# A change to a kernel

A Trainium2 kernel in Tile. Each change is traced through the code before it is run; then its result is given, and at the end why.

## The inputs

From the reference program:

~~~python
D_MODEL = 1024
BATCH = 1
SEQ = 256
DEPTH = 2
CTX_LEN = 256
GRID_W = 64
ROPE_DIM = 32
ROPE_BASE = 10000.0
DA_HEADS = 6
DA_QK = ROPE_DIM
DA_V = 2 * DA_QK
NA_HEADS = 6
NA_DIM = 64
NA_KH = 8
NA_KW = 16
MLA_HEADS = 4
MLA_Q_RANK = 256
MLA_KV_RANK = 128
MLA_NOPE = 64
MLA_ROPE = ROPE_DIM
MLA_V = 64
MIX_WIDTH = DA_HEADS * DA_V + NA_HEADS * NA_DIM + MLA_HEADS * MLA_V
SPLITS = (DA_HEADS * 2 * DA_QK, DA_HEADS * 2 * DA_QK, DA_HEADS * DA_V,
          NA_HEADS * NA_DIM, NA_HEADS * NA_DIM, NA_HEADS * NA_DIM,
          MLA_Q_RANK, MLA_KV_RANK, MLA_ROPE)
W_IN_COLS = sum(SPLITS)
SPLIT_POINTS = tuple(int(v) for v in np.cumsum(SPLITS)[:-1])
DA_SCALE = DA_QK ** -0.5
NA_SCALE = NA_DIM ** -0.5
MLA_SCALE = (MLA_NOPE + MLA_ROPE) ** -0.5
D_FF = 2816
CONV_W = 3
Q_BLOCK = 128
LN_EPS = 1e-6
NEG_INF = -1e30
DEEPNORM_ALPHA = (2 * DEPTH) ** 0.25
DEEPNORM_BETA = (8 * DEPTH) ** -0.25
kernel_name = "hybrid_diffmla_natten_convffn_dit"
~~~

The reference program's inputs, by name, type and shape:

~~~text
x: float32 [1, 256, 1024]
c: float32 [1, 1024]
ctx: float32 [1, 256, 1024]
c_ctx: float32 [1024]
w_ada: float32 [2, 1024, 6144]
b_ada: float32 [2, 6144]
w_in: float32 [2, 1024, 2720]
lam_q1: float32 [2, 32]
lam_k1: float32 [2, 32]
lam_q2: float32 [2, 32]
lam_k2: float32 [2, 32]
diff_norm_w: float32 [2, 64]
na_rpb: float32 [2, 6, 15, 31]
mla_q_norm_w: float32 [2, 256]
mla_kv_norm_w: float32 [2, 128]
w_uq: float32 [2, 256, 384]
w_ukv: float32 [2, 128, 512]
w_out: float32 [2, 1024, 1024]
ln1_g: float32 [2, 1024]
ln1_b: float32 [2, 1024]
w_up: float32 [2, 1024, 5632]
conv_w: float32 [2, 3, 5632]
conv_b: float32 [2, 5632]
w_down: float32 [2, 2816, 1024]
ln2_g: float32 [2, 1024]
ln2_b: float32 [2, 1024]
~~~

## The kernel

This version passes the check below. Parts that the changes do not touch are left out, as marked.

~~~python
import math
from contextlib import ExitStack
import numpy as np
import concourse.bass as bass
import concourse.tile as tile
from concourse import mybir
F32 = mybir.dt.float32
F32R = mybir.dt.float32r
AF = mybir.ActivationFunctionType
ALU = mybir.AluOpType
AX = mybir.AxisListType
PSUM = bass.MemoryType.PSUM
L = 2
D = 1024
KD = 8
SEQ = 256
GRID_W = 64
D_FF = 2816
NFF = 22
HA, HB, HC = 6, 6, 4
EPS = 1e-6
ALPHA = (2 * L) ** 0.25
A_SCALE = 32 ** -0.5
B_SCALE = 64 ** -0.5
C_SCALE = 96 ** -0.5
NEG = -1e30
CTX, LAT = slice(0, 256), slice(256, 512)
ROT = [16 * (i // 16) + (i % 16 + 8) % 16 for i in range(32)]
CORE = (("qf",), ("vm",), ("sq",), ("pT",), ("rpb",), ("p1",), ("rot",),
        ("cosk", "sink", "bones", "ones", "m01", "mneg"), ("st", "stq", "stk"), ("p0",), ("vt",))
ORDERS = ("v0 ck cq v1 mk aq0 mq ak1 bq2 C1 ak0 aq1 C0 aq2 A0 bk1 ak2 A1 bk2 bq1 f A2 bk0 bq0 v2 B2 B0 W3 B1 W0 W1",
          "cq v0 ck mq aq1 v1 aq2 mk ak0 ak1 C0 aq0 C1 ak2 f A1 bq0 bk1 A0 bk0 bk2 bq1 A2 bq2 v2 B0 B1 W3 W1 B2 W0")
EARLY = (0, 4)
PF = 2
DP = (2, 1)
RX = 8
XB = (2, 2, 2, 3)
HMB = (2, 2, 3, 2)
PRE = ((0, 1),)
EF = (12, 13, 14)
NMOD = (1, 0, 5, 1, 5)
DEFER = ((2, 4), (1, 3))
class Slices:
    def __init__(self, ap):
        self.ap = ap
    def tile(self, shape, dt, tag=None, name=None, bufs=1):
        o = {"ac0": 0, "ac1": 1024, "bada": 2048}[tag]
        return self.ap[:, o:o + shape[1]]
class Pools:
    def __init__(self, groups):
        self.groups = groups
    def tile(self, shape, dt, tag=None, name=None, bufs=1):
        key = tag or name
        for pl, keys in self.groups:
            if key in keys:
                return pl.tile(shape, dt, tag=key, name=name, bufs=bufs)
        raise KeyError(key)
def build(nc, tc, st, I, out):
    P = 128
    def pool(stack, name, side="left"):
        return stack.enter_context(tc.tile_pool(name=name, bufs=1, side=side, reuse_waits="tile"))
    const = pool(st, "const")
    sm = st.enter_context(tc.tile_pool(name="sm", bufs=8))
    wp = pool(st, "wp")
    tmp = pool(st, "tmp")
    h1 = pool(st, "h1")
    ps = st.enter_context(tc.tile_pool(name="ps", bufs=1, space=PSUM))
    dp = st.enter_context(tc.tile_pool(name="dp", bufs=1, space=bass.MemoryType.DRAM))
    V, S, G, T = nc.vector, nc.scalar, nc.gpsimd, nc.tensor
    def bank(tag, bufs):
        return ps.tile([P, 512], F32, tag=tag, name=tag, bufs=bufs)
    def acc():
        return bank("acc", 3)
    def adap():
        return bank("ada", 1)
    def scp():
        return bank("sc", 2)
    def tpp():
        return bank("tp", 2)
    def load(dst, src):
        nc.sync.dma_start(out=dst, in_=src)
    def wraw(n):
        return wp.tile([P, n], F32, tag="raw", name="raw", bufs=4)
    def wsplit(src, n, pl=None, tag="", bufs=3, gate=None, ring=False):
        raw = pl.tile([P, n], F32, tag="raw" + tag, name="raw", bufs=1) if pl and bufs == 1 and not ring else wraw(n)
        load(raw, src)
        if gate is not None:
            r3 = raw.rearrange("p (k c) -> p k c", k=2)
            G.tensor_tensor(r3, r3, gate.unsqueeze(1).to_broadcast([P, 2, 512]), ALU.mult)
        pl = pl or wp
        hi = pl.tile([P, n], F32R, tag="whi" + tag, name="whi", bufs=bufs)
        lo = pl.tile([P, n], F32R, tag="wlo" + tag, name="wlo", bufs=bufs)
        S.copy(hi, raw)
        V.tensor_tensor(lo, raw, hi.bitcast(F32), ALU.subtract)
        return hi, lo
    def split_from(src, hi, lo):
        S.copy(hi, src)
        V.tensor_tensor(lo, src, hi.bitcast(F32), ALU.subtract)
    def split_scaled(src, hi, lo, scale):
        S.mul(hi, src, scale)
        V.scalar_tensor_tensor(lo, src, scale, hi.bitcast(F32), ALU.mult, ALU.subtract)
    def mm3(o, lh, ll, rh, rl, first, last):
        T.matmul(o, lhsT=lh, rhs=rh, start=first, stop=False)
        T.matmul(o, lhsT=lh, rhs=rl, start=False, stop=False)
        return T.matmul(o, lhsT=ll, rhs=rh, start=False, stop=last).ins
    def f_mm(po, w, k0, ks, c, first, last):
        for k in ks:
            r = mm3(po[:, c], w[0][:, k - k0, :], w[1][:, k - k0, :], hT["hi"][:, k, c], hT["lo"][:, k, c],
                    first and k == ks[0], last and k == ks[-1])
        return r
    def v_mm(po, w, ks, pr, e, first, last):
        tok = slice(256 * pr + 128 * e, 256 * pr + 128 * e + 128)
        for k in ks:
            hi, lo = w[k // 4]
            r = mm3(po[:, 256 * e:256 * e + 256], hT["hi"][:, k, tok], hT["lo"][:, k, tok],
                    hi[:, k % 4, :], lo[:, k % 4, :], first and k == ks[0], last and k == ks[-1])
        return r
    def kview(w, k):
        return [a.rearrange("p (k c) -> p k c", k=k) for a in w]
    LO, HI = list(range(4)), list(range(4, KD))
    early = {}
    cT = const.tile([P, KD, 2], F32, name="cT")
    load(cT, I["cT"])
    ident = const.tile([P, P], F32, name="ident")
    load(ident, I["ident"])
    scT = const.tile([P, KD, 32], F32, name="scT")
# ... lines 127 to 130 left out
    mhalf = const.tile([P, 1], F32, name="mhalf")
    V.memset(mhalf, -0.5)
    epsc = const.tile([P, 1], F32, name="epsc")
    V.memset(epsc, EPS)
    K = {}
    def load_consts():
        K["nrm"] = const.tile([P, L, 4], F32, name="nrm")
        load(K["nrm"], I["nrm"])
        K["lamv"] = const.tile([P, L, 4, 32], F32, name="lamv")
        load(K["lamv"].rearrange("p l a b -> p (l a b)"), I["lamv"].partition_broadcast(P))
    def load_tables(ap):
        for n, w in (("cosk", 256), ("sink", 256),
                     ("bones", 128), ("ones", 128), ("m01", 64), ("mneg", 64)):
            K[n] = ap.tile([P, w], F32, name=n)
            load(K[n], I[n])
    ROUNDS = {"e0": (0, 128), "e1": (256, 128), "a0": (0, 256), "a1": (512, 256), "b": (2048, 512), "c": (4096, 256), "d": (5120, 256)}
    adaT = {}
    garow = {}
    def ada_w(l, r, k, h):
        c0 = ROUNDS[r][0]
        if K.get("start"):
            raw = K["start"].tile([P, 1024], F32, tag="rawx", name="rawx", bufs=RX)
# ... lines 153 to 167 left out
    def ada_vec(l, r, ap, conds):
        w = ROUNDS[r][1]
        nh = w // 256
        po = None
        for h in range(nh):
            ac = [ap.tile([P, 1024], F32, tag=f"ac{c}", name="ac", bufs=1) for c in conds]
            for k in range(KD):
# ... lines 175 to 181 left out
                yield
            po = po or tpp()
            for c in conds:
                for j in range(4 // nh):
# ... lines 186 to 188 left out
        ada_fin(l, r, po, ap, ("bada", "ac0", 1024))
    def ada(l, r):
        w = ROUNDS[r][1]
        po = adap()
        nh = max(w // 256, 1)
        nk = 2 if r[0] == "e" else 1
# ... lines 195 to 205 left out
    def ada_fin(l, r, po, pl, tags=("bada", "adarow", 512)):
        w = ROUNDS[r][1]
        bt = pl.tile([P, 512], F32, tag=tags[0], name="bada", bufs=1)[:, 0:w]
        load(bt, I["b_ada_" + r][l])
        row = pl.tile([P, tags[2]], F32, tag=tags[1], name="adarow", bufs=1)[:, 0:w]
        V.tensor_tensor(row, po[:, 0:w], bt, ALU.add)
        ni = w // 128
        if r != "d":
# ... lines 214 to 216 left out
            at = const.tile([P, 2, 4, ni], F32, tag="adaT" + r, name="adaT" + r, bufs=2)
# ... lines 218 to 223 left out
        if r in "bd":
            scr = dp.tile([2, D], F32, tag="scr" + r, name="scr", bufs=2)
# ... lines 226 to 229 left out
    def pump(n):
        while n and pend:
            try:
                next(pend[0])
                n -= 1
            except StopIteration:
                pend.pop(0)
    def flush():
        while pend:
            pump(1)
    def shift_scale(l, ffn, k, c):
        def col(r, j, i):
            return adaT[l, r][:, c, j, i:i + 1]
        if not ffn and l == 0 and k < 4:
            return col(f"e{k // 2}", k % 2, 0), col(f"e{k // 2}", 2 + k % 2, 0)
        if not ffn:
            r = f"a{k // 4}"
            return col(r, k % 4 // 2, k % 2), col(r, 2 + k % 4 // 2, k % 2)
        return col("b", 2 + k // 4, k % 4), col("c", k // 2, k % 2)
    def gate_row(l, r, cond, j, slot):
        t = tmp.tile([P, 512], F32, tag=("bada", "adarow")[slot], name="gate", bufs=1)
        load(t, garow[l, r][cond, 512 * j:512 * j + 512].partition_broadcast(P))
        return t
    def lnrow(pl, name, l):
        t = pl.tile([P, D], F32, tag=name, name=name, bufs=1)
        load(t, I[name][l].partition_broadcast(P))
        return t
    hT = {"last": silu_c}
    def half_stats(src, j, sb=None):
        sb = sb or sm.tile([P, 2, 6], F32, tag="bn", name="bn")
        V.bn_stats(sb[:, j, :], src[:, 512 * j:512 * j + 512])
        return sb
    def stats(src, sb=None):
        sb = half_stats(src, 1, sb or half_stats(src, 0))
        mv = sm.tile([P, 4], F32, tag="mv", name="mv")
        V.bn_aggr(mv[:, 0:2], sb)
        V.tensor_scalar_add(mv[:, 2:3], mv[:, 1:2], EPS)
        rs = sm.tile([P, 2], F32, tag="rs", name="rs")
        hT["pow"] = G.tensor_tensor(rs[:, 0:1], mv[:, 2:3], mhalf, ALU.pow).ins
        return mv, rs
    def centred(src, sums, pl, jt):
        junk = pl.tile([P, 512], F32, tag=jt, name="junk", bufs=1 + (jt == "xn")).bitcast(mybir.dt.bfloat16)
        mv = sm.tile([P, 4], F32, tag="mv", name="mv")
        hT["nm"] = V.tensor_scalar(mv[:, 0:1], sums[0], sums[1], -1.0 / D, ALU.add, ALU.mult).ins
        hT["ac"] = S.activation(junk, src, AF.Square, bias=mv[:, 0:1], accum_out=mv[:, 1:2]).ins
        V.tensor_scalar(mv[:, 2:3], mv[:, 1:2], 1.0 / D, EPS, ALU.mult, ALU.add)
        rs = sm.tile([P, 2], F32, tag="rs", name="rs")
        hT["pow"] = G.tensor_tensor(rs[:, 0:1], mv[:, 2:3], mhalf, ALU.pow).ins
        return mv, rs
    def shift(mv, rs):
        V.scalar_tensor_tensor(rs[:, 1:2], mv[:, 0:1], -1.0, rs[:, 0:1], ALU.mult, ALU.mult)
    def new_h():
        hT["hi"] = h1.tile([P, KD, 512], F32R, tag="hi", name="hhi")
        hT["lo"] = h1.tile([P, KD, 512], F32R, tag="lo", name="hlo")
    def modulated(lp, l, ffn, t, src, normed=False, gs=((0, 4), (4, 4)), sums=None):
        cond = 1 if t < 2 else 0
        if not normed:
            mv, rs = sums
            V.tensor_tensor(rs[:, 1:2], mv[:, 0:1], rs[:, 0:1], ALU.mult)
        for k0, n in gs:
            xs = src[:, 128 * k0:128 * (k0 + n)]
            if normed:
                xn = xs
            else:
                xn = lp.tile([P, 512], F32, tag="xn", name="xn", bufs=XB[l + 2 * ffn])
                G.tensor_scalar(xn, xs, rs[:, 0:1], rs[:, 1:2], ALU.mult, ALU.add)
            pt = tpp()
            for i in range(n):
                T.transpose(pt[:, 128 * i:128 * i + 128], xn[:, 128 * i:128 * i + 128], ident)
            h = lp.tile([P, 4, 128], F32, tag="hmod", name="hmod", bufs=2 if normed else HMB[l + 2 * ffn])[:, 0:n, :]
            nm = NMOD[0 if normed else 1 + l + 2 * ffn]
            if nm > 4:
                nm = 4 if (k0 == 4) == (nm == 5) else 0
            for i in range(n):
                sh, scl = shift_scale(l, ffn, k0 + i, cond)
                if i >= nm:
                    S.activation(h[:, i, :], pt[:, 128 * i:128 * i + 128], AF.Identity, scale=scl, bias=sh)
                else:
                    V.tensor_scalar(h[:, i, :], pt[:, 128 * i:128 * i + 128], scl, sh, ALU.mult, ALU.add)
            hi = hT["hi"][:, k0:k0 + n, 128 * t:128 * t + 128]
            lo = hT["lo"][:, k0:k0 + n, 128 * t:128 * t + 128]
            hT["mod"] = S.copy(hi, h).ins
            V.tensor_tensor(lo, h, hi.bitcast(F32), ALU.subtract)
    def proj(w, cols, m=P):
        hi, lo = (a.rearrange("p (k c) -> p k c", k=KD) for a in w)
        po = acc()
        for c in cols:
            for k in range(KD):
                mm3(po[:m, c], hi[:, k, :], lo[:, k, :], hT["hi"][:, k, c], hT["lo"][:, k, c],
                    k == 0, k == KD - 1)
        return po
    def rope(ap, dst, po, p0, p1, cos, sin):
        r = ap.tile([P, 256], F32, tag="rot", name="rot", bufs=2)
        V.stream_shuffle(r[p0:p1], po[p0:p1, LAT], ROT)
        V.tensor_tensor(r[p0:p1], r[p0:p1], sin[p0:p1], ALU.mult)
        V.tensor_tensor(dst, po[p0:p1, LAT], cos[p0:p1], ALU.mult)
        V.tensor_tensor(dst, dst, r[p0:p1], ALU.add)
    def softmax_rows(sc, nk, ap, tag):
        nm = sm.tile([P, 1], F32, tag="nm", name="nm")
        V.reduce_max(nm, sc[:, 0:nk], axis=AX.X, negate=True)
        p = ap.tile([P, 512], F32, tag=tag, name="p", bufs=2)
        sums = sm.tile([P, 2], F32, tag="sums", name="sums")
        hT["exp"] = S.activation(p[:, 0:nk], sc[:, 0:nk], AF.Exp, bias=nm, accum_out=sums[:, 0:1]).ins
        V.reciprocal(sums[:, 1:2], sums[:, 0:1])
        return p, sums
    def to_pT(ap, p, nk):
        pT = ap.tile([P, 4, 128], F32, tag="pT", name="pT", bufs=4)
        pt = tpp()
        for kc in range(nk // P):
            T.transpose(pt[:, 128 * kc:128 * kc + 128], p[:, 128 * kc:128 * kc + 128], ident)
        S.copy(pT[:, 0:nk // P, :], pt[:, 0:nk].rearrange("p (k q) -> p k q", q=P))
        return pT
    def pv(po, qt, pTs, vt, c0, nk):
        n = nk // P
        for kc in range(n):
            for e in range(2):
                T.matmul(po[64 * e:64 * e + 64, 128 * qt:128 * qt + 128],
                         lhsT=vt[:, kc, c0 + 64 * e:c0 + 64 * e + 64],
                         rhs=pTs[e][:, kc, :], start=(kc == 0), stop=(kc == n - 1), tile_position=(0, 64 * e))
    ALL = slice(0, 512)
    K["res"] = None
    xr = {}
    lst = ExitStack()
    lp = pool(lst, "la0", "right")
    xin = {}
    xn0 = {}
    def load_x(ts):
        for t in ts:
            x = lp.tile([P, D], F32, tag="xin", name="xin", bufs=4)
            src = I["ctx"] if t < 2 else I["x"]
            load(x, src[(t % 2) * P:(t % 2) * P + P, :])
            xin[t] = x
    def norm_x(ts):
        for t in ts:
            mv, rs = stats(xin[t])
            shift(mv, rs)
            S.activation(xin[t], xin[t], AF.Identity, scale=rs[:, 0:1], bias=rs[:, 1:2])
    K["start"] = lp
    new_h()
    load_x([2, 3])
    norm_x([2, 3])
    pend.append(ada(0, "e0"))
    flush()
    ew = {i: kview(wsplit(I["w_f"][0, i, :, 0:512], 512, lp, f"e{i}", 1), 4) for i in EF}
    ev = {0: kview(wsplit(I["w_v"][0, 0, 0], 1024, lp, "ev", 1), 4)}
    for i in EF:
        early[i] = (acc(), None, [(c, HI) for c in (LAT, CTX)])
    early["v"] = ({pr: scp() for pr in (1, 0)}, {}, HI, (1, 0))
    load_x([0, 1])
    for part, nxt in (((0, 2), "e1"), ((2, 2), "a1")):
        ks = [part[0], part[0] + 1]
        pend.append(ada(0, nxt))
        for pr, c in ((1, LAT), (0, CTX)):
            if c == CTX and ks[0] == 0:
                norm_x([0, 1])
            fin = c == CTX and ks[0] == 2
            for t in (2 * pr, 2 * pr + 1):
                modulated(lp, 0, False, t, xin[t], True, [part])
            if fin:
                v_mm(early["v"][0][pr], ev, ks, pr, 0, False, False)
                flush()
                for t in (2, 3):
                    modulated(lp, 0, False, t, xin[t], True, [(4, 4)])
            for i in EF:
                f_mm(early[i][0], ew[i], 0, ks, c, c == LAT and ks[0] == 0, False)
                pump(1)
            for e in range(fin, 2):
                v_mm(early["v"][0][pr], ev, ks, pr, e, e == 0 and ks[0] == 0, False)
                pump(1)
        flush()
    for t in (0, 1):
        modulated(lp, 0, False, t, xin[t], True, [(4, 4)])
    lst.close()
    del K["start"]
    for l in range(L):
# ... lines 405 to 407 left out
        lam_init = 0.8 - 0.6 * math.exp(-0.3 * l)
        qc = LAT if last else ALL
        nq = 256 if last else 512
        q0c = 256 if last else 0
        toks = [2, 3] if last else [2, 3, 0, 1]
        conds = [0] if last else [0, 1]
        streams = [("lat", 256, 512)] if last else [("lat", 256, 512), ("ctx", 0, 256)]
# ... lines 415 to 418 left out
        pr = sm.tile([P, 2, 32], F32, tag="lampr", name="lampr", bufs=2)
        lam = sm.tile([P, 4], F32, tag="lam", name="lam")
# ... lines 421 to 427 left out
        nw = sm.tile([P, 4], F32, tag="nw", name="nw")
        V.tensor_scalar_mul(nw[:, 0:1], K["nrm"][:, l, 0:1], 1.0 - lam_init)
        V.tensor_scalar_mul(nw[:, 1:3], K["nrm"][:, l, 1:3], C_SCALE)
        mix = [h2.tile([P, KD, nq], F32R, tag=n, name="mix" + n) for n in ("hi", "lo")]
        core = ExitStack()
        ap = Pools([(pool(core, f"at{l}_{i}", "right"), keys) for i, keys in enumerate(CORE)])
        load_tables(ap)
        vt = ap.tile([P, 4, 800], F32, name="vt")
        vm = ap.tile([P, 4, 256], F32, name="vm")
        def proj_v(u):
            if u == 1:
                return proj_vk()
            c0 = 272 * u
            pos, w, ks, prs = early.pop("v", (None, {}, LO + HI, (1, 0)))
            for kb in sorted({k // 4 for k in ks}):
                w[kb] = w.get(kb) or kview(wsplit(I["w_v"][l, u, kb], 1024), 4)
            for pr in (1, 0):
                pump(PF)
                po = pos[pr] if pos else acc()
                for e in range(2):
                    if pr in prs:
                        v_mm(po, w, ks, pr, e, ks[0] == 0, e == 1 or ks[0] == 0)
                S.copy(vt[:, 2 * pr:2 * pr + 2, c0:c0 + 256], po.rearrange("p (t c) -> p t c", t=2))
        def proj_vk():
# ... lines 452 to 455 left out
            for t in (2, 3, 0, 1):
                tok = slice(128 * t, 128 * t + 128)
                po = acc()
                for k in range(KD):
                    hi, lo = w[k // 3 * 3]
# ... lines 461 to 463 left out
                S.copy(vt[:, t, 256:544], po[:, 0:288])
        def fm(i, cols):
            if i in early:
                po, w, rest = early.pop(i)
                k0 = 0 if w else 4
                w = w or kview(wsplit(I["w_f"][l, i, :, 512:1024], 512), 4)
                pump(PF)
                for c, ks in rest:
                    f_mm(po, w, k0, ks, c, False, c == CTX)
                return po
            w = wsplit(I["w_f"][l, i], 1024)
            pump(PF)
            return proj(w, [LAT, CTX] if cc["early"] and cols == ALL else [cols])
        def score3(banks, q, k, rows, r0, qs, nk):
            for t, (a, b) in enumerate(((0, 0), (0, 1), (1, 0))):
                for n, sc in enumerate(banks):
                    r = slice(r0 + rows * n, r0 + rows * n + rows)
                    T.matmul(sc[:, 0:nk], lhsT=q[r, a, qs], rhs=k[r, b, 0:nk], start=t == 0, stop=t == 2,
                             tile_position=(r.start, 0))
        def st_q(dt=F32R):
            return ap.tile([P, 2, nq], dt, tag="stq" if last else "st", name="stq", bufs=7 if last else 9)
        def st_k(dt=F32R):
            return ap.tile([P, 2, 512], dt, tag="stk" if last else "st", name="stk", bufs=8 if last else 9)
        late = ([], [])
        def drain(n, lag):
            while len(late[n]) > lag:
                late[n].pop(0)()
        def heads(i, sco, vv, c0, fin):
            for name, q0, nk in streams:
                box = {}
                for qt in range(2):
                    qs = slice(q0 - q0c + 128 * qt, q0 - q0c + 128 * qt + 128)
                    pTs = []
                    def finish(qt=qt, pTs=pTs, box=box, nk=nk, q0=q0):
                        if qt == 0:
                            box["po"] = tpp()
                        pv(box["po"], qt, pTs, vv, c0 + 128 * i, nk)
                        if qt == 1:
                            fin(box["po"][:, 0:256], slice(q0 - q0c, q0 - q0c + 256))
                    for e in range(2):
                        p = sco(2 * i + e, e, qs, qt, nk, name)
                        def transposed(p=p, e=e, pTs=pTs, nk=nk, finish=finish):
                            pTs.append(to_pT(ap, p, nk))
                            if e == 1:
                                late[1].append(finish)
                        late[0].append(transposed)
                        drain(0, 1)
                        drain(1, 1)
        def simple_fin(k):
            def f(po, c):
                split_from(po, mix[0][:, k, c], mix[1][:, k, c])
            return f
        def normed(sc, nk):
            p, s = softmax_rows(sc, nk, ap, "p0")
            V.tensor_scalar_mul(p[:, 0:nk], p[:, 0:nk], s[:, 1:2])
            return p
        aqs, aks = {}, {}
        def proj_aq(i):
            po = fm(i, qc)
            q = ap.tile([P, 512], F32, tag="qf", name="qf", bufs=2)
            rope(ap, q[:, LAT], po, 0, P, K["cosk"], K["sink"])
            if not last:
                S.copy(q[:, CTX], po[:, CTX])
            aqs[i] = st_q()
            split_scaled(q[:, qc], aqs[i][:, 0, :], aqs[i][:, 1, :], A_SCALE)
        def proj_ak(i):
            po = fm(3 + i, ALL)
            k = ap.tile([P, 512], F32, tag="qf", name="kf", bufs=2)
            rope(ap, k[:, LAT], po, 0, P, K["cosk"], K["sink"])
            S.copy(k[:, CTX], po[:, CTX])
            aks[i] = st_k()
            split_from(k, aks[i][:, 0, :], aks[i][:, 1, :])
        def attn_a(i):
            def sco(h, e, qs, qt, nk, name):
                banks = [scp() for _ in range(2)]
                score3(banks, aqs[i], aks[i], 32, 64 * e, qs, nk)
                (p0, s0), (p1, s1) = [softmax_rows(sc, nk, ap, f"p{m}") for m, sc in enumerate(banks)]
                V.tensor_tensor(s1[:, 1:2], s1[:, 1:2], lam[:, 2:3], ALU.mult)
                V.tensor_scalar_mul(p1[:, 0:nk], p1[:, 0:nk], s1[:, 1:2])
                V.scalar_tensor_tensor(p0[:, 0:nk], p0[:, 0:nk], s0[:, 1:2], p1[:, 0:nk], ALU.mult, ALU.add)
                return p0
            def fin(po, c):
                sq = ap.tile([P, 256], F32, tag="sq", name="sq", bufs=2)
                S.activation(sq, po, AF.Square)
                pm = tpp()
                T.matmul(pm[:, 0:256], lhsT=K["bones"], rhs=sq, start=True, stop=True)
                S.activation(sq, pm[:, 0:256], AF.Ln, bias=epsc)
                S.activation(sq, sq, AF.Exp, scale=-0.5)
                V.scalar_tensor_tensor(sq, po, nw[:, 0:1], sq, ALU.mult, ALU.mult)
                split_from(sq, mix[0][:, i, c], mix[1][:, i, c])
            heads(i, sco, vt, 0, fin)
        bqs, bks = {}, {}
        def proj_bq(i):
            po = fm(6 + i, qc)
            bqs[i] = st_q()
            split_scaled(po[:, qc], bqs[i][:, 0, :], bqs[i][:, 1, :], B_SCALE)
        def proj_bk(i):
            po = fm(9 + i, ALL)
            bks[i] = st_k()
            split_from(po, bks[i][:, 0, :], bks[i][:, 1, :])
        def attn_b(i):
            banks = []
            def sco(h, e, qs, qt, nk, name):
                if e == 0:
                    banks[:] = [scp() for _ in range(2)]
                    score3(banks, bqs[i], bks[i], 64, 0, qs, nk)
                sc = banks[e]
                if name == "lat":
                    bt = ap.tile([P, 256], F32, tag="rpb", name="rpb", bufs=3)
                    load(bt, I["rpb"][l, h, qt])
                    b3 = bt.rearrange("p (a c) -> p a c", c=64)
                    with tc.issue_after(hT["pow"]):
                        G.tensor_tensor(b3, b3, K["m01"].unsqueeze(1).to_broadcast([P, 4, 64]), ALU.mult)
                    G.tensor_tensor(b3, b3, K["mneg"].unsqueeze(1).to_broadcast([P, 4, 64]), ALU.add)
                    V.tensor_tensor(sc[:, LAT], sc[:, LAT], bt, ALU.add)
                return normed(sc, nk)
            heads(i, sco, vt, 416 if i else 384, simple_fin(3 + i))
        def rms_fm(pos, n, c, wcol, dst):
            pm = tpp()
            sqs = []
            for po in pos:
                sq = ap.tile([P, 512], F32, tag="p0", name="csq", bufs=2)
                S.activation(sq[:, c], po[:, c], AF.Square)
                sqs.append(sq)
            for i, sq in enumerate(sqs):
                T.matmul(pm[:, c], lhsT=K["ones"], rhs=sq[:, c], start=(i == 0), stop=(i == len(sqs) - 1))
            sq = sqs[0]
            S.activation(sq[:, c], pm[:, c], AF.Ln, scale=1.0 / n, bias=epsc)
            S.activation(sq[:, c], sq[:, c], AF.Exp, scale=-0.5)
            tq = ap.tile([P, 512], F32, tag="p1", name="tq", bufs=2)
# ... lines 594 to 597 left out
            for i, po in enumerate(pos):
                y = ap.tile([P, 512], F32, tag="p1", name="cy", bufs=2)
# ... lines 600 to 603 left out
        def proj_cq():
            cq = [st_q() for _ in range(2)]
            cc["q"] = cq
            rms_fm([fm(12, qc), fm(13, qc)], 256, qc, nw[:, 1:3],
                   [[cq[j][:, i, :] for i in range(2)] for j in range(2)])
        def proj_ck():
            cc["kv"] = st_k()
            rms_fm([fm(14, ALL)], 128, ALL, K["nrm"][:, l, 3:4], [[cc["kv"][:, j, :]] for j in range(2)])
        def proj_mk():
# ... lines 613 to 617 left out
            kr = mk[0][64:96, 0, :]
            rope(ap, kr[:, LAT], pkr, 64, 96, K["cosk"], K["sink"])
            S.copy(kr[:, CTX], pkr[64:96, CTX])
            for h in range(1, 4):
                G.tensor_copy(mk[h // 2][64:96, h % 2, :], kr)
            uh, ul = wsplit(I["w_ukv"][l], 512)
            for i in range(2):
                po = acc()
                c = slice(128 * i, 128 * i + 128)
                mm3(po, uh[:, c], ul[:, c], ckv[:, 0, :], ckv[:, 1, :], True, True)
                S.copy(mk[i][0:64, 0, :], po[0:64, :])
                S.copy(mk[i][0:64, 1, :], po[64:128, :])
            for t in range(4):
                po = acc()
                tok = slice(128 * t, 128 * t + 128)
                mm3(po[:, 0:256], ckv[:, 0, tok], ckv[:, 1, tok], uh[:, 256:512], ul[:, 256:512], True, True)
                S.copy(vm[:, t, :], po[:, 0:256])
        def proj_mq():
# ... lines 636 to 638 left out
            for i in range(3):
                po = acc()
                for k in range(2):
                    c = slice(128 * i, 128 * i + 128)
# ... lines 643 to 646 left out
            q = ap.tile([P, 512], F32, tag="qf", name="qr", bufs=2)
            rope(ap, q[:, LAT], po, 0, P, K["cosk"], K["sink"])
            if not last:
                S.copy(q[:, CTX], po[:, CTX])
            for h in range(4):
                S.copy(mq[h // 2][64:96, h % 2, :], q[32 * h:32 * h + 32, qc])
        def attn_c(i):
            def sco(h, e, qs, qt, nk, name):
                sc = scp()
                T.matmul(sc[:, 0:nk], lhsT=mq[i][0:96, e, qs], rhs=mk[i][0:96, e, 0:nk], start=True, stop=True)
                return normed(sc, nk)
            heads(i, sco, vm, 0, simple_fin(6 + i))
        if not last:
            pend.extend([ada(l, "b"), ada(l, "c")])
        outp = {}
        odone = []
        gts = []
        def out_mm(po, t, jb, w, kk, done):
            j = 2 * jb + kk
            tok = slice(128 * t - q0c, 128 * t - q0c + 128)
            c = slice(512 * kk, 512 * kk + 512)
            mm3(po, mix[0][:, j, tok], mix[1][:, j, tok], w[0][:, c], w[1][:, c],
                not done and kk == 0, len(done) == 3 and kk == 1)
        def out_early(jb):
            if last and not gts:
                gts.extend(gate_row(l, "b", 0, hf, hf) for hf in range(2))
            for hf in range(2 if last else 1):
                w = wsplit(I["w_out"][l, hf, jb], 1024, gate=gts[hf] if last else None)
                for t in toks:
                    if not odone:
                        outp[t, hf] = acc() if len(outp) < 3 else adap()
                for kk in range(2):
                    for t in toks:
                        out_mm(outp[t, hf], t, jb, w, kk, odone)
            odone.append(jb)
        parts = {"W": out_early, "cq": proj_cq, "ck": proj_ck, "mk": proj_mk, "mq": proj_mq, "v": proj_v, "aq": proj_aq,
                 "ak": proj_ak, "bq": proj_bq, "bk": proj_bk, "A": attn_a, "B": attn_b, "C": attn_c, "f": flush}
        seq = ORDERS[l].split()
        for n, part in enumerate(seq):
            cc["early"] = n < EARLY[l]
            parts[part.rstrip("0123")](*map(int, part[len(part.rstrip("0123")):]))
        with tc.issue_after(hT["exp"]):
            S.preload_act_table_set("silu_and_others")
        drain(0, 0)
        drain(1, 0)
        core.close()
        def resid(ts, name):
            rp = pool(rst if ts[0] < 2 else st, name, "right")
            for t in ts:
                xr[t] = rp.tile([P, D], F32, name=f"xr{t}")
                src = I["ctx"] if t < 2 else I["x"]
                load(xr[t], src[(t % 2) * P:(t % 2) * P + P, :])
        rst = ExitStack()
        if l == 0:
            resid([2, 3], "rlat")
            resid([0, 1], "rctx")
        rsum = {}
        def gated(gates, po, t, hf):
            c = slice(512 * hf, 512 * hf + 512)
            if hf == 0:
                rsum[t] = sm.tile([P, 4], F32, tag="rsum", name="rsum")
                V.memset(rsum[t][:, 3:4], 0.0)
            if not last:
                V.tensor_tensor(po, po, gates[1 if t < 2 else 0], ALU.mult)
            V.scalar_tensor_tensor(xr[t][:, c], xr[t][:, c], ALPHA, po, ALU.mult, ALU.add,
                                   accum_out=rsum[t][:, hf:hf + 1])
        pst = {}
        first_half = {}
        def out_norm(pl, g, b, t):
            mv, rs = stats(xr[t], first_half[t])
            y = pl.tile([P, D], F32, tag="pn", name="pn", bufs=2)
            halves = [slice(512 * hf, 512 * hf + 512) for hf in range(2)]
            for c in halves:
                V.scalar_tensor_tensor(y[:, c], xr[t][:, c], mv[:, 0:1], g[:, c], ALU.subtract, ALU.mult)
            for c in halves:
                V.scalar_tensor_tensor(xr[t][:, c], y[:, c], rs[:, 0:1], b[:, c], ALU.mult, ALU.add)
                load(out[128 * (t - 2):128 * (t - 2) + 128, c], xr[t][:, c])
        def jt(pl):
            return "junk" if pl is lf else "xn"
        def pre(pl, g, t):
            r = rsum[t]
            mv, rs = centred(xr[t], (r[:, 0:1], r[:, 1:2]), pl, jt(pl))
            pst[t] = mv, rs, pl, g
        def pre2(t):
            mv, rs, pl, g = pst[t]
            y = pl.tile([P, D], F32, tag="pn", name="pn", bufs=1 + last)
            V.scalar_tensor_tensor(y, xr[t], mv[:, 0:1], g, ALU.add, ALU.mult)
            pst[t] = y, rs
        def post(pl, b, t):
            r = rsum[t]
            y, rs = pst.pop(t)
            hT["dv"] = V.scalar_tensor_tensor(xr[t], y, rs[:, 0:1], b, ALU.mult, ALU.add, accum_out=r[:, 2:3]).ins
            pst[t] = centred(xr[t], (r[:, 2:3], r[:, 3:4]), pl, jt(pl))
        def token_major(pl, rnd, name, order, act, off, wpl, nres, head, tail, allres=False, nkeep=0):
            nb = len(order)
            def mm(po, t, jb, w, kk, first=None, fin=None):
                j = 2 * jb + kk
                first = jb == order[0] if first is None else first
                fin = jb == order[-1] if fin is None else fin
                tok = slice(128 * t - off, 128 * t - off + 128)
                c = slice(512 * kk, 512 * kk + 512)
                mm3(po, act(0, j)[:, tok], act(1, j)[:, tok], w[0][:, c], w[1][:, c],
                    first and kk == 0, fin and kk == 1)
            def blk(ws, hf, jb, n):
                if jb not in ws:
                    ws[jb] = wsplit(I[name][l, hf, jb], 1024, wpl, f"s{hf}", n, gts[hf] if last else None)
                return ws[jb]
            if allres:
                rem = [jb for jb in order if jb not in odone]
                ws = {}
                for i, jb in enumerate(rem):
                    for hf in range(2):
                        ws[jb, hf] = wsplit(I[name][l, hf, jb], 1024, wpl if i else None, f"r{hf}" if i else "", 1 if i else 3,
                                            gts[hf], True)
                for t in toks:
                    for i, jb in enumerate(rem):
                        for hf in range(2):
                            for kk in range(2):
                                out_mm(outp[t, hf], t, jb, ws[jb, hf], kk, odone + rem[:i])
                            if i == len(rem) - 1:
                                gated(None, outp[t, hf], t, hf)
                    head(t)
                tail(toks)
                return
            if last:
                gts[:] = [gate_row(l, rnd, 0, hf, hf) for hf in range(2)]
            gates = [None if last else gate_row(l, rnd, c, 0, c) for c in conds]
            if name == "w_out":
                pos = {t: outp[t, 0] for t in toks}
                rem = [jb for jb in order if jb not in odone]
            else:
                pos = {t: acc() if t else adap() for t in toks}
                rem = order
            passes = ([2, 3], [0, 1])[:len(conds)]
            st_ord = [order[:nb - nres] for _ in passes]
            if nkeep and len(passes) > 1:
                st_ord[1] = st_ord[0][-nkeep:] + st_ord[0][:-nkeep]
            blocks = [(0, jb) for jb in rem] + [(1, jb) for jb in st_ord[0]]
            if len(passes) > 1:
                blocks += [(1, jb) for jb in st_ord[1][nkeep:]]
            ready = []
            def fetch(n):
                while blocks and len(ready) < n:
                    hf, jb = blocks.pop(0)
                    ready.append(wsplit(I[name][l, hf, jb], 1024, gate=gts[hf] if last else None))
            def take():
                fetch(1)
                w = ready.pop(0)
                return w
            for i, jb in enumerate(rem):
                w = take()
                fetch(1)
                if i < len(rem) - 1:
                    pump(DP[0])
                for kk in range(2):
                    for t in toks:
                        mm(pos[t], t, jb, w, kk)
            for t in toks:
                gated(gates, pos[t], t, 0)
                if last:
                    first_half[t] = half_stats(xr[t], 0)
            gates = [None if last else gate_row(l, rnd, c, 1, c) for c in conds]
            ws = {}
            kept = {}
            for n, ts in enumerate(passes):
                pos = {t: acc() for t in ts}
                for i, jb in enumerate(st_ord[n]):
                    w = kept.pop(jb, None) or take()
                    if n == 0 and len(passes) > 1 and jb in st_ord[1][:nkeep]:
                        kept[jb] = w
                    elif not kept:
                        fetch(1)
                    pump(DP[1])
                    for kk in range(2):
                        for t in ts:
                            mm(pos[t], t, jb, w, kk, i == 0, nres == 0 and i == nb - 1)
                for t in ts:
                    for jb in order[nb - nres:]:
                        w = blk(ws, 1, jb, nres)
                        for kk in range(2):
                            mm(pos[t], t, jb, w, kk, nres == nb and jb == order[0], jb == order[-1])
                    gated(gates, pos[t], t, 1)
                    head(t)
                tail(ts)
        post_st = ExitStack()
        fst = ExitStack()
        ust = ExitStack()
        up = pool(ust, f"up{l}", "right")
        JB = 14
        nlat = 0 if last else 3
        off = 256 if last else 0
        conv = up.tile([P, 2 * NFF, 4], F32, name="conv")
        load(conv, I["conv"][l])
        gt = []
        def g_tiles(pl, n, name, shared=False):
            ts = [pl.tile([P, n, nq], F32R, tag=h if shared else name + h, name=name + h) for h in ("hi", "lo")]
            gt.extend([(ts[0][:, i, :], ts[1][:, i, :]) for i in range(n)])
        def gsl(v, j):
            return gt[j][v]
        def up_pair(j, c):
            n = c.stop - c.start
            co = slice(c.start - off, c.stop - off)
            u = []
            for v in range(2):
                with ExitStack() as hold:
                    if DEFER[l][0] <= 2 * j + v < DEFER[l][1]:
                        for r in hT["t3"]:
                            hold.enter_context(tc.issue_after(r))
                    w = pre_w.get((j, v)) or wsplit(I["w_up"][l, j, v], 1024)
                po = proj(w, [c])
                cw = conv[:, 2 * j + v, :]
                t = up.tile([P, nq], F32, tag=f"u{v}", name="u", bufs=2)[:, 0:n]
                S.activation(t, po[:, c], AF.Identity, scale=cw[:, 1:2], bias=cw[:, 3:4])
                p3 = po[:, c].rearrange("p (s n) -> p s n", n=256)
                t3 = t.rearrange("p (s n) -> p s n", n=256)
                V.scalar_tensor_tensor(t3[:, :, 1:], p3[:, :, 0:255], cw[:, 0:1], t3[:, :, 1:], ALU.mult, ALU.add)
                V.scalar_tensor_tensor(t3[:, :, 0:255], p3[:, :, 1:], cw[:, 2:3], t3[:, :, 0:255], ALU.mult, ALU.add)
                u.append(t)
                if v == 0 or j % 4 == 0:
                    pump(1)
            hT["last"] = S.activation(u[0], u[0], AF.Silu).ins
            V.tensor_tensor(u[1], u[0], u[1], ALU.mult)
            split_from(u[1], gsl(0, j)[:, co], gsl(1, j)[:, co])
        pp = pool(post_st, f"po{l}", "right")
        lf = pool(post_st, f"lf{l}", "right")
        wo_st = ExitStack()
        wo = pool(wo_st, f"wo{l}", "right")
        pre_w = {}
        if last:
            for j, v in PRE:
                pre_w[j, v] = wsplit(I["w_up"][l, j, v], 1024, wo, f"u{j}{v}", 1, ring=True)
        g1, b1 = lnrow(pp, "ln1_g", l), lnrow(pp, "ln1_b", l)
        new_h()
        def head1(t):
            pre(lf, g1, t)
            if not (last and t == 3):
                pre2(t)
        def tail1(ts):
            mix_up = ts[0] < 2
            if mix_up:
                wo_st.close()
                g_tiles(pool(fst, f"gA{l}"), nlat, "gA")
                up_pair(0, LAT)
            nm = hT["nm"]
            for t in ts:
                if last and t == 3:
                    with tc.issue_after(hT["nm"]):
# ... lines 894 to 900 left out
            if mix_up:
                up_pair(1, LAT)
            for t in ts:
                if t in pst:
                    modulated(lf, l, True, t, xr[t], sums=pst.pop(t))
            if last and PRE:
                hT["t3"] = hT["mod"],
            if mix_up:
                up_pair(2, LAT)
        token_major(pp, "b", "w_out", [3, 0, 1, 2], lambda v, j: mix[v][:, j, :], 256 if last else 0, wo, 4, head1, tail1,
                    allres=last)
# ... lines 912 to 917 left out
        for j in range(nlat):
            up_pair(j, CTX)
        if npre:
            for j in range(npre):
# ... lines 922 to 928 left out
        for j in range(nlat + npre, NFF):
            up_pair(j, qc)
        flush()
        ust.close()
        pq = pool(fst, f"pq{l}", "right")
        g2, b2 = lnrow(pq, "ln2_g", l), lnrow(pq, "ln2_b", l)
        if not last:
            sc = Slices(h1.tile([P, KD, 512], F32R, tag="hi", name="adasc").bitcast(F32).rearrange("p k c -> p (k c)"))
            pend.extend([ada_vec(l + 1, "b", sc, (0,)), ada_vec(l + 1, "c", sc, (0,)), ada_vec(l + 1, "d", sc, (0,))])
        def head2(t):
            if last:
                out_norm(pq, g2, b2, t)
            else:
                pre(pq, g2, t)
                pre2(t)
        def tail2(ts):
            if last:
                return
            for t in ts:
                post(pq, b2, t)
            hold = ExitStack()
            if 2 in ts:
                flush()
                new_h()
            else:
                for i in (12, 13, 14):
                    w = kview(wsplit(I["w_f"][l + 1, i], 1024), KD)
                    early[i] = (acc() if i < 14 else scp(), w, [(CTX, LO + HI)] if i == 14 else [])
                    f_mm(early[i][0], w, 0, LO + HI, LAT, True, i < 14)
                w = {kb: kview(wsplit(I["w_v"][l + 1, 0, kb], 1024), 4) for kb in range(2)}
                early["v"] = ({1: scp(), 0: acc()}, w, LO + HI, (0,))
                for e in range(2):
                    r = v_mm(early["v"][0][1], w, LO + HI, 1, e, True, True)
                hold.enter_context(tc.issue_after(r))
            with hold:
                for t in ts:
                    modulated(pq, l + 1, False, t, xr[t], sums=pst.pop(t))
        token_major(pq, "d", "w_down", list(range(NFF // 2)), gsl, off, pq, 4 if last else 0, head2, tail2,
                    nkeep=0 if last else 2)
        fst.close()
        rst.close()
        hst.close()
def _tables():
    t = np.arange(SEQ)
    inv = 10000.0 ** (-np.arange(0, 16, 2, dtype=np.float64) / 16)
    pos = np.stack([t // GRID_W, t % GRID_W]).astype(np.float64)
    cos = np.zeros((128, SEQ))
    sin = np.zeros((128, SEQ))
    for p in range(128):
        i = p % 32
        a = pos[i // 16] * inv[i % 8]
        cos[p] = np.cos(a)
        sin[p] = np.sin(a) * (-1.0 if i % 16 < 8 else 1.0)
    f = np.float32
    c = {"cosk": cos.astype(f), "sink": sin.astype(f)}
# ... lines 984 to 989 left out
    c0 = np.clip(col - 8, 0, GRID_W - 16)
    band = (col[None, :] >= c0[:, None]) & (col[None, :] < c0[:, None] + 16)
    band = np.broadcast_to(band[None, :, :], (2, GRID_W, GRID_W)).reshape(128, GRID_W)
    c["m01"] = band.astype(f)
    c["mneg"] = np.where(band, 0.0, NEG).astype(f)
    return c
def _layout(I):
    f = np.float32
    A = _tables()
# ... lines 999 to 1025 left out
    A["w_down"] = I["w_down"].reshape(L, 11, 2, 128, 2, 512).transpose(0, 4, 1, 3, 2, 5).reshape(L, 2, 11, 128, 1024)
    cw = np.concatenate([I["conv_w"], I["conv_b"][:, None]], 1)
    A["conv"] = cw.reshape(L, 4, 2, NFF, 128).transpose(0, 4, 3, 2, 1).reshape(L, 128, 2 * NFF, 4)
    dn = np.concatenate([I["diff_norm_w"]] * 2, -1)
# ... lines 1030 to 1033 left out
    cc = np.arange(GRID_W)
    dr = r[None, :] - r[:, None] + 7
    dc = np.clip(cc[None, :] - cc[:, None], -15, 15) + 15
    rp = I["na_rpb"][:, :, dr[:, None, :, None], dc[None, :, None, :]]
    A["rpb"] = rp.reshape(L, HB, 2, 128, 256)
    for n in ("ln1_g", "ln1_b", "ln2_g", "ln2_b"):
        A[n] = I[n]
    return {k: np.ascontiguousarray(a, dtype=f) for k, a in A.items()}
def kernel(**inputs):
    import concourse.bacc as bacc
    from concourse.bass_utils import run_bass_kernel_spmd
    arrays = _layout({k: np.asarray(v) for k, v in inputs.items()})
    nc = bacc.Bacc("TRN2", target_bir_lowering=False, num_devices=1)
    I = {n: nc.dram_tensor(f"in_{n}", a.shape, F32, kind="ExternalInput").ap() for n, a in arrays.items()}
    o = nc.dram_tensor("out_0", (SEQ, D), F32, kind="ExternalOutput").ap()
    with tile.TileContext(nc) as tc:
        with ExitStack() as st:
            build(nc, tc, st, I, o)
    r = run_bass_kernel_spmd(nc, [{f"in_{n}": a for n, a in arrays.items()}], core_ids=[0])
    return r.results[0]["out_0"].reshape(1, SEQ, D)
~~~

## The check

Each version is built for the chip and then run in the instruction-level simulator with its race detector on. The run must end, and the outputs must be finite and agree with the reference within bounds. A version can fail by a data race, a semaphore race, a deadlock, NaN or inf, wrong values, a read of memory that it has not written, or a refusal by the build. The simulator fills memory that was never written with NaN and refuses most reads of bytes that still belong to an earlier tile. Tile gives a tile its slot at its first write; tiles of one tag take their slots in the order in which the code first writes them, while other ready work may be reordered; a deadlock over slots is found when the kernel is built. The race detector takes semaphore waits and drains, with what follows from them, as order. Queue order serves between TensorE's matmuls and transposes, except in the row-tile case below; on another engine it does not order a compute instruction's write after an earlier compute instruction's read, whatever the distance. It also counts as data races, when nothing orders them, two engines on one PSUM bank and 32-partition quadrant, reads included; two matmuls from different row tiles of one tiling mode into one bank and quadrant; and two Pool instructions in which different Q7 cores both read or both write the same 16 partitions, the cores being counted from each operand's start partition. A wait on an engine's compute instruction covers its earlier compute instructions. Most reads of SBUF or PSUM bytes last written under another tensor's name are refused, padding included.

## Change 1, to the kernel above

~~~diff
--- before.py
+++ after.py
@@ -70,11 +70,11 @@
     def bank(tag, bufs):
         return ps.tile([P, 512], F32, tag=tag, name=tag, bufs=bufs)
     def acc():
-        return bank("acc", 3)
+        return bank("acc", 2)
     def adap():
-        return bank("ada", 1)
+        return bank("sc", 4)
     def scp():
-        return bank("sc", 2)
+        return bank("sc", 4)
     def tpp():
         return bank("tp", 2)
     def load(dst, src):
@@ -534,10 +534,12 @@
             aks[i] = st_k()
             split_from(k, aks[i][:, 0, :], aks[i][:, 1, :])
         def attn_a(i):
+            banks = []
             def sco(h, e, qs, qt, nk, name):
-                banks = [scp() for _ in range(2)]
-                score3(banks, aqs[i], aks[i], 32, 64 * e, qs, nk)
-                (p0, s0), (p1, s1) = [softmax_rows(sc, nk, ap, f"p{m}") for m, sc in enumerate(banks)]
+                if e == 0:
+                    banks[:] = [scp() for _ in range(4)]
+                    score3(banks, aqs[i], aks[i], 32, 0, qs, nk)
+                (p0, s0), (p1, s1) = [softmax_rows(sc, nk, ap, f"p{m}") for m, sc in enumerate(banks[2 * e:2 * e + 2])]
                 V.tensor_tensor(s1[:, 1:2], s1[:, 1:2], lam[:, 2:3], ALU.mult)
                 V.tensor_scalar_mul(p1[:, 0:nk], p1[:, 0:nk], s1[:, 1:2])
                 V.scalar_tensor_tensor(p0[:, 0:nk], p0[:, 0:nk], s0[:, 1:2], p1[:, 0:nk], ALU.mult, ALU.add)
~~~

### Trace

1. The diff, hunk by hunk.
   - `acc()`: tag "acc" goes from 3 PSUM slots to 2.
   - `adap()`: tag "ada" with 1 slot is dropped; these tiles now come from tag "sc" with `bufs=4`.
   - `scp()`: tag "sc" goes from 2 slots to 4.
   - `attn_a`: a `banks` list is shared by both values of `e`. At `e == 0` four `scp()` tiles are taken and one `score3` call with `r0 = 0` fills them; each `e` then uses `banks[2 * e:2 * e + 2]`.

2. PSUM space. Every `bank` tile is [128, 512] fp32, which is 2048 bytes per partition, one bank. Before: 3 + 1 + 2 + 2 = 8. After: acc 2, sc 4, tp 2, again 8. The Trainium skill's PSUM page gives 8 banks per partition, so the pool fits. Both callers of tag "sc" give `bufs=4`, so the tag is consistent.

3. Rows in the new `score3`. Question: do four banks get the same head halves as before? Before, `r = slice(r0 + rows * n, ...)` with `r0 = 64 * e` and n in 0, 1 gave rows 0 and 32 for e = 0, then 64 and 96 for e = 1. After, r0 = 0 and n = 0..3 give 0, 32, 64, 96. Bank 2e + m holds rows 64e + 32m in both versions. `tile_position=(r.start, 0)` takes 0, 32, 64, 96, all of which the old code also reached. Each row tile writes its own PSUM tile, so two row tiles do not meet in one bank.

4. Lifetime of the `banks` list. Question: can a deferred closure see replaced banks? `heads` calls `sco(2 * i + e, e, ...)` for e = 0, then e = 1, within one `qt`. The deferred `transposed` binds `p`, an SBUF tile, and does not read `banks`. At e = 1 the list still holds the four tiles of this `qt`. Closed by `for e in range(2): p = sco(...)`.

5. Users of "acc" at the start of the program. The code runs `for i in EF: early[i] = (acc(), None, [(c, HI) for c in (LAT, CTX)])` with `EF = (12, 13, 14)`. That makes three "acc" tiles, call them E12, E13, E14. A tile gets its slot at its first write. In the first pass of the part loop (`part` = (0, 2), `c` = LAT), `for i in EF: f_mm(early[i][0], ...)` writes them in the order E12, E13, E14, each with `start` at `c == LAT and ks[0] == 0`.
   - E12 takes slot 0.
   - E13 takes slot 1.
   - E14 needs a third slot. It must wait until E12 or E13 is released.

6. When is E12 or E13 released? A release depends on all accessors of the tile. The start loop keeps accumulating into them with `last` False. Then `fm(i, cols)` does `early.pop(i)`, adds the rest `f_mm(po, w, k0, ks, c, False, c == CTX)` over k = 4..7, and returns `po`. For 12 and 13 this occurs in `proj_cq`: `rms_fm([fm(12, qc), fm(13, qc)], 256, ...)`. There `S.activation(sq[:, c], po[:, c], AF.Square)` reads each `po`, so the release lies no earlier than these reads.

7. Could the scheduler run `proj_cq` ahead of E14, so that a slot comes free? `ORDERS[0]` begins "v0 ck cq". `proj_ck` calls `rms_fm([fm(14, ALL)], ...)`, so E14's use comes before that of E12 and E13 in the code. In `rms_fm`, `sq = ap.tile(..., tag="p0", name="csq", bufs=2)` is first written by the Square activation of `po`. For `ck` that `po` is E14; for `cq` the two are E12 and E13. Tiles of one tag are first written in code order, so `ck`'s csq must be written before either csq of `cq`. `ck`'s csq needs the finished E14.

8. The circle, put together.
   - E14's first matmul waits for a slot held by E12 or E13.
   - E12's and E13's release waits for their Square reads in `proj_cq`.
   - Each of those reads writes a csq of tag "p0", which comes after `ck`'s csq in that tag's order.
   - `ck`'s csq is the Square of E14, which has no slot.

   Nothing outside the circle can free an "acc" slot: only E12 and E13 have taken one. Some lines of `rms_fm` are left out, but the printed Square lines alone form the cycle. In the old version `bank("acc", 3)` gave E14 its own slot.

9. Between the start loop and `ck`, `v0` takes no "acc" tile: `early.pop("v", ...)` returns `pos` made of two `scp()` tiles, so `po = pos[pr] if pos else acc()` does not call `acc()`. This neither helps nor changes the cycle.

10. Further "acc" users, for completeness. `out_early` takes `acc() if len(outp) < 3 else adap()` and holds the tiles until `gated`. In layer 0, `toks` is [2, 3, 0, 1], so W3 opens three "acc" tiles that W0 and W1 extend; two slots cannot hold them, as the first two need four `w_out` blocks, each also read by the third, and "whi" has three slots. The early slots alone already stop the build, and this is a second, later stall.

11. In `tail2` of layer 0, `early[12]` and `early[13]` take "acc", `early[14]` takes `scp()`, and `early["v"]` holds `{1: scp(), 0: acc()}`. The last "acc" there is first written in `proj_v`, after "cq" in `ORDERS[1]` has used 12 and 13. That place closes with two slots.

12. `adap()` on "sc". An open `ada` round may hold one "sc" slot while `attn_a` wants four. Bank 0's second and third matmuls do not depend on bank 3's first write, so a reordered schedule could free a slot. The body of `ada` is partly left out; this is left open and is not needed for the verdict.

13. Weighing. The row mapping, bank count and closure are sound. The slot cycle among E12, E13 and E14 exists on every schedule, comes first in the program, and is of the kind found when the kernel is built. The forecast is a deadlock over the "acc" slots, ahead of the later one in `out_early`.

Verdict before the run: it deadlocks (chance of passing: 3 in 100).

### Result

The version deadlocked.

~~~text
DeadlockException: Deadlock detected!
Tile rsum_9286 (needed by I-9287, InstMemset from kernel.py::710) is waiting for a slot of tag 'rsum' (without tag= or offset=, a tile's tag is its name) of pool 'sm' (bufs=8); all of that tag's slots are held by rsum_3603, rsum_3607, rsum_3611, rsum_3615, rsum_6396, rsum_6400, rsum_6404, rsum_6408.
Tile acc_196 (needed by I-254, InstMatmult from kernel.py::103) is waiting for a slot of tag 'acc' (without tag= or offset=, a tile's tag is its name) of pool 'ps' (bufs=2); all of that tag's slots are held by acc_194, acc_195.
Tile whi_878 (needed by I-880, InstTensorCopy from kernel.py::93) is waiting for a slot of tag 'whi' (without tag= or offset=, a tile's tag is its name) of pool 'wp' (bufs=3); all of that tag's slots are held by whi_713, whi_866, whi_872.
Tile gate_3569 (needed by I-3570, InstDMACopy from kernel.py::81) is waiting for a slot of tag 'bada' of pool 'tmp' (bufs=1); all of that tag's slots are held by bada_1427.
Tile raw_1188 (needed by I-1189, InstDMACopy from kernel.py::81) is waiting for a slot of tag 'raw' (without tag= or offset=, a tile's tag is its name) of pool 'wp' (bufs=4); all of that tag's slots are held by raw_1053, raw_1091, raw_1144, raw_876.
If the tiles on a line above must be live at the same time, raise bufs= for their tag or give some of them another tag.
  line 1051, in kernel: with tile.TileContext(nc) as tc:
~~~

## Trying a fix

Steps 5 to 8 found it: acc_196 is E14, waiting at I-254 while acc_194 and acc_195, E12 and E13, hold both slots. Step 10 covers `out_early`; the "w_down" `pos` also needs three. All three places need one tile moved to "sc", which has four slots.

~~~diff
--- before.py
+++ after.py
@@ -374,5 +374,5 @@
     ev = {0: kview(wsplit(I["w_v"][0, 0, 0], 1024, lp, "ev", 1), 4)}
     for i in EF:
-        early[i] = (acc(), None, [(c, HI) for c in (LAT, CTX)])
+        early[i] = (acc() if i < 14 else scp(), None, [(c, HI) for c in (LAT, CTX)])
     early["v"] = ({pr: scp() for pr in (1, 0)}, {}, HI, (1, 0))
     load_x([0, 1])
@@ -677,5 +677,5 @@
                 for t in toks:
                     if not odone:
-                        outp[t, hf] = acc() if len(outp) < 3 else adap()
+                        outp[t, hf] = acc() if len(outp) < 2 else adap()
                 for kk in range(2):
                     for t in toks:
@@ -778,5 +778,5 @@
                 rem = [jb for jb in order if jb not in odone]
             else:
-                pos = {t: acc() if t else adap() for t in toks}
+                pos = {t: acc() if t > 1 else adap() for t in toks}
                 rem = order
             passes = ([2, 3], [0, 1])[:len(conds)]
~~~

At the start "acc" holds E12 and E13, while "sc" holds E14, two `early["v"]` tiles and one `ada` round: exactly four. From W3 two output tiles on "sc" leave two for `attn_b`; "w_down" uses two of each tag. PSUM stays at 8 banks. The risk is a left-out part, likely around `npre`, that holds three "acc" tiles, or an `ada` round open across `attn_a`; its first two banks can finish and free slots, so a pass is expected. Chance of passing: 82 in 100.

The patched version passed the check.

The pass confirms the cause named for E14, and nothing of the change is given up: two "acc" slots, four "sc" slots and the single `score3` call stay. The patch cures the fault; it was not run on a chip. "uses two of each tag" holds in layer 0 only: in layer 1 `toks` is [2, 3], both on "acc". The risk named around `npre` was a guess at left-out lines. No run tested the `out_early` and "w_down" hunks alone.

## Why change 1 failed

The rule that decides the case is Tile's: a tile takes its slot at its first write, and tiles of one tag are first written in code order, so "p0" puts block 14's Square ahead of those that the release of blocks 12 and 13 waits for. In the kernel before the change, `bank("acc", 3)` protected these lines with a slot for each block. The other waits in the message are likely consequences or later stalls.

On a chip. The build stops while the instructions are being ordered, so no program exists and nothing reaches a chip.

The trace in hindsight. The forecast was right; steps 5 to 8 decided it, and of `rms_fm` they need only the printed Square lines. Step 10's second stall was not run separately, but the code supports it: in layer 0 the first two output tiles need four `w_out` blocks, each also needed by the tile left without a slot, and "whi" has three slots. The trace missed a like group in `token_major`, where `acc() if t else adap()` holds three "acc" tiles over eleven `w_down` blocks in layer 0. Step 12's doubt is settled for this kernel: the patched version keeps `adap()` on "sc" beside the four banks of `attn_a`, and it builds and passes.

To carry over. When a change lowers a tag's `bufs`, count at every caller how many of its tiles are open together, above all accumulators kept in a dict for later parts, and check whether any release waits behind the tile left without a slot.
